# A change to a kernel

A Trainium2 kernel in Tile. Each change is traced through the code before it is run; then its result is given, and at the end why.

## The inputs

From the reference program:

~~~python
D_MODEL = 1024
BATCH = 1
SEQ = 1024
DEPTH = 1
CHUNK = 64
Q_BLOCK = 128
HEAD_DIM_A = 64
N_HEADS_A = D_MODEL // (2 * HEAD_DIM_A)
ATTN_WIDTH = N_HEADS_A * 2 * HEAD_DIM_A
ROPE_THETA = 10000.0
POOL_WINDOWS = (2, 4, 8, 16)
POOL_GROUPS = len(POOL_WINDOWS)
POOL_WIDTH = D_MODEL // 2
POOL_GROUP_DIM = POOL_WIDTH // POOL_GROUPS
N_BRANCHES = 2
IN_WIDTH = 3 * ATTN_WIDTH + POOL_WIDTH + N_BRANCHES * D_MODEL
SPLIT_POINTS = (ATTN_WIDTH, 2 * ATTN_WIDTH, 3 * ATTN_WIDTH, 3 * ATTN_WIDTH + POOL_WIDTH)
N_GROUPS = 4
EXPERTS_PER_GROUP = 8
N_EXPERTS = N_GROUPS * EXPERTS_PER_GROUP
TOP_K = 2
EXPERT_FF = D_MODEL // 2
MOE_BLOCK = 256
LN_EPS = 1e-5
RMS_EPS = 1e-5
ALPHA = (2.0 * DEPTH) ** 0.25
BETA = (8.0 * DEPTH) ** -0.25
NEG_INF = -1e30
kernel_name = 'hybrid_diffattn_pool_hmoe_deepnorm'
_first_inputs = setup_inputs
_narrow_inputs = setup_inputs
~~~

The reference program's inputs, by name, type and shape:

~~~text
x: float32 [1, 1024, 1024]
positions: int32 [1, 1024]
w_in: float32 [1, 1024, 5632]
gate_bias: float32 [1, 2048]
lam_vecs: float32 [1, 4, 64]
subln_gain: float32 [1, 128]
w_pool: float32 [1, 4, 128, 128]
pool_scale: float32 [1, 512]
w_branch_a: float32 [1, 1024, 1024]
w_branch_b: float32 [1, 512, 1024]
w_out: float32 [1, 1024, 1024]
ln1_gain: float32 [1, 1024]
ln1_bias: float32 [1, 1024]
w_router_group: float32 [1, 1024, 4]
b_router_group: float32 [1, 4]
w_router_expert: float32 [1, 1024, 32]
b_router_expert: float32 [1, 32]
w_gate_up: float32 [1, 32, 1024, 1024]
w_down: float32 [1, 32, 512, 1024]
ln2_gain: float32 [1, 1024]
ln2_bias: float32 [1, 1024]
~~~

## The kernel

This version passes the check below. Parts that the changes do not touch are left out, as marked.

~~~python
import math
from collections import deque
from contextlib import ExitStack
from functools import partial
import numpy as np
import concourse.bass as bass
import concourse.tile as tile
from concourse import mybir
F32 = mybir.dt.float32
F32R = mybir.dt.float32r
BF = mybir.dt.bfloat16
I32 = mybir.dt.int32
AF = mybir.ActivationFunctionType
OP = mybir.AluOpType
AX = mybir.AxisListType
IO = bass.IndirectOffsetOnAxis
DRAM = bass.MemoryType.DRAM
PSUM = bass.MemoryType.PSUM
T = 1024
D = 1024
NH = 8
NE = 32
CAP = 96
NBLK = -(-T // CAP)
ROWS = NBLK * CAP
MAXB = 2 * T // CAP
ALPHA = 2.0 ** 0.25
LAMBDA_INIT = 0.8 - 0.6 * math.exp(-0.3 * 0)
EPS = 1e-5
MAGIC = 1.5 * 2.0 ** 23
NEG = -1e30
BIG = 1e30
RS_BITS, RS_C, RS_K = float(0x5F1FFFF9), 2.38924456, 1 / 0.703952253
PE_N = 0.4167
LN2 = math.log(2.0)
W_BUFS = 5
NS = 15
NS2 = 9
NM = 1
M_AT = (13,)
WH_BUFS = 5
XT_BUFS = 1
HT_BUFS = 1
Y_BUFS = 2
NXG = 4
ROPE_POOL = (1,)
SQ_HI = 1
SQ_LO = 1
MEAN_LAG = 1
B = tuple(2300.0 + 550.0 * i for i in range(8))
FR = (0.5, 0.25, 0.25)
S5_LATE = ((32, "turn", 6),)
S5 = {
    1: (),
    2: ((13, "turn", 0), (15, "route", 0)),
    3: ((1, "turn", 1), (3, "route", 1), (8, "places", 0), (11, "turn", 2), (13, "place", 0), (13, "route", 2), (14, "places", 1)),
    4: ((2, "place", 1), (4, "places", 2), (10, "turn", 3), (10, "place", 2), (12, "route", 3)),
    5: ((3, "places", 3), (10, "turn", 4), (10, "place", 3), (12, "route", 4)),
    7: ((3, "places", 4), (10, "turn", 5), (10, "place", 4), (12, "route", 5), (21, "places", 5), (26, "place", 5)) + S5_LATE,
}
S5_END = (("logits", 6), ("route", 6), ("turn", 7), ("weights", 6), ("logits", 7), ("route", 7), ("places", 6), ("weights", 7), ("place", 6), ("places", 7), ("place", 7))
Y_OUT = (6, 7)
COMB = ()
M4 = 4
LN2_ORDER = tuple(range(8))
DVE_STATS = (0, 4)
LN2_LAST = 7
C_ID = 0
C_IOTA, C_FREQ, C_RCNT, C_P, C_DOWN, C_PAY, C_N = 128, 224, 225, 241, 242, 250, 314
P_GB, P_SUB, P_PS, P_N = 0, 16, 17, 21
def constants():
    c = np.zeros((128, C_N), np.float32)
    c[:, C_ID:C_ID + 128] = np.eye(128)
    c[:, C_IOTA:C_IOTA + CAP] = np.arange(CAP)
    freq = (np.float64(10000.0) ** (-np.arange(32, dtype=np.float64) * (2.0 / 64))).astype(np.float32)
    c[:, C_FREQ] = np.tile(freq, 4)
    c[:, C_RCNT:C_RCNT + 16] = 1.0 / np.arange(1, 17)
    c[:, C_P] = np.arange(128)
    c[:, C_DOWN:C_DOWN + 8] = 8 - np.arange(8)
    tok = np.arange(128)[:, None, None] + 128 * np.arange(8)[:, None]
    for i, v in ((0, tok), (1, tok), (3, tok + 1)):
        c[:, C_PAY:].reshape(128, 8, 2, 4)[..., i] = v
    return c
def table():
    t = np.zeros((NE, NBLK, CAP, 4), np.float32)
    t[..., 0] = 4 * T
    t[..., 1] = 4 * T
    return t.reshape(NE * ROWS, 4)
def body(tc, ctx, A, out):
    nc = tc.nc
    PE, ACT, DVE, POOL, SP = nc.tensor, nc.scalar, nc.vector, nc.gpsimd, nc.sync
    cp = ctx.enter_context(tc.tile_pool(name="cp", bufs=1))
    S = ctx.enter_context(tc.tile_pool(name="S", bufs=NS))
    smp = tc.tile_pool(name="sm", bufs=1)
    sm = smp.__enter__()
    dr = ctx.enter_context(tc.tile_pool(name="dr", bufs=1, space=DRAM))
    uid = [0]
    ph3 = tc.tile_pool(name="ph3", reuse_waits="tile", bufs=1)
    ph = {"ph3": ph3.__enter__()}
    def nm(s):
        uid[0] += 1
        return f"{s}{uid[0]}"
    def slot(shape, dt, name):
        return S.tile([128] + shape, dt, name=nm(name), tag="S", bufs=NS)
    def slot2(shape, dt, name):
        return ph["S2"].tile([128] + shape, dt, name=nm(name), tag="S2", bufs=NS2)
    def raw4(shape, name="raw", dt=F32):
        return sm.tile([128] + shape, dt, name=nm(name), tag="raw4", bufs=2)
    def st(shape, name="st", dt=F32):
        return sm.tile([128] + shape, dt, name=nm(name), tag="st", bufs=8)
    def os_(shape, name="os", dt=F32):
        return ph["ph3"].tile([128] + shape, dt, name=nm(name), tag="os" if len(shape) < 2 else "os2", bufs=6 if len(shape) < 2 else 1)
    def tiny(shape, name, dt=F32, bufs=2):
        return (ph["S2"] if "S2" in ph else sm).tile([128] + shape, dt, name=nm(name), tag="t_" + name, bufs=bufs)
    def r(ap):
        return ap.bitcast(F32)
    def split(hi, lo, src):
        ACT.copy(hi, src)
        DVE.tensor_sub(lo, src, r(hi))
    def rsqrt_steps(y, x, q):
        return [
            lambda: (ACT.activation(y, x.bitcast(I32), AF.Exp, scale=-0.5 * LN2 / 2 ** 23, bias=rs_b),
                     ACT.activation(q, y, AF.Square)),
            lambda: (DVE.tensor_mul(x, x, q), DVE.scalar_tensor_tensor(q, x, -4.2, x, op0=OP.add, op1=OP.mult)),
            lambda: (DVE.scalar_tensor_tensor(q, q, 7.0, x, op0=OP.add, op1=OP.mult),
                     DVE.scalar_tensor_tensor(y, q, -7.0, y, op0=OP.add, op1=OP.mult)),
        ]
    def mm3(ps, a, b, start, stop):
        PE.matmul(ps, a[0], b[0], start=start, stop=False)
        PE.matmul(ps, a[0], b[1], start=False, stop=False)
        PE.matmul(ps, a[1], b[0], start=False, stop=stop)
    cst = cp.tile([128, C_N], F32, name="cst")
    par = cp.tile([128, P_N], F32, name="par")
    ident = cst[:, C_ID:C_ID + 128]
    eps = cp.tile([128, 1], F32, name="eps")
    DVE.memset(eps, EPS)
    rs_b = cp.tile([128, 1], F32, name="rs_b")
    DVE.memset(rs_b, 0.5 * LN2 * (127 - 0.0430))
    gain8 = cp.tile([128, 1], F32, name="gain8")
    neglam = cp.tile([128, 1], F32, name="neglam")
    RQ = [dr.tile([4, 32, 6, T], F32, name=f"RQ{p}") for p in range(4)]
    RK = [dr.tile([4, 32, 4, T], F32, name=f"RK{p}") for p in range(4)]
    RV = [dr.tile([2, T, 256], F32, name=f"RV{p}") for p in range(4)]
    OT = [dr.tile([128, 2, T], F32, name=f"OT{h}") for h in range(6)]
    Z = [dr.tile([128, T], F32, name=f"Z{m}") for m in range(8)]
    G0 = [dr.tile([128, T], F32, name=f"G0{m}") for m in range(8)]
    X1 = dr.tile([T, D], F32, name="X1")
    Y = dr.tile([T, D], F32, name="Y")
    TAB = dr.tile([NE * ROWS, 4], F32, name="TAB")
    order = A["order"]
    where = {k: i for i, k in enumerate(order)}
    n_half = 2 * where["wo", 0] + W_BUFS
    raws, halves = {}, {}
    state = {"conv": 0, "fill": 0.0}
    def w_load(i):
        if i < len(order) and i not in raws:
            raws[i] = raw4([1024], "wraw")
            SP.dma_start(raws[i], A["w1"][i])
    def w_ahead(n):
        while state["conv"] < min(n, n_half):
            j = state["conv"]
            w_load(j // 2)
            t = sm.tile([128, 2, 512], F32R, name=nm("w"), tag="w", bufs=W_BUFS)
            split(t[:, 0], t[:, 1], raws[j // 2][:, 512 * (j % 2):512 * (j % 2) + 512])
            halves[j] = t
            state["conv"] = j + 1
            if j % 2:
                w_load(j // 2 + 1)
                w_load(j // 2 + 2)
    def wt(key, j):
        i = 2 * where[key] + j
        w_ahead(i + 1)
        return halves[i].rearrange("p h (a b) -> p h a b", a=2 if key[0] == "v" else 4)
    def w_done(key, j):
        i = 2 * where[key] + j
        halves.pop(i)
        w_ahead(i + 1 + W_BUFS)
    xT = []
    ps1 = tc.tile_pool(name="ps1", reuse_waits="tile", bufs=8, space=PSUM)
    p1 = ps1.__enter__()
    pu = [[p1.tile([128, 512], F32, name=f"pu{m}{h}", tag="u", bufs=8) for h in range(2)] for m in range(4)]
    tabs = slot([2, T], F32, "tabs")
    tt = slot([2, T], F32, "tt")
    pf = slot([2, T], F32, "pf")
    for k in range(8):
        xr = raw4([T], "xr")
        SP.dma_start(xr, A["xT"][k])
        ur = st([512], "ur")
        SP.dma_start(ur, A["wu"][k])
        xt = slot([2, T], F32R, "xT")
        split(xt[:, 0], xt[:, 1], xr)
        xT.append(xt)
        uh, ul = st([512], "uh", F32R), st([512], "ul", F32R)
        split(uh, ul, ur)
        for m in range(4):
            for h in range(2):
                c, t = slice(m * 128, m * 128 + 128), slice(h * 512, h * 512 + 512)
                mm3(pu[m][h], (uh[:, c], ul[:, c]), (xt[:, 0, t], xt[:, 1, t]), k == 0, k == 7)
        if k == 1:
            lam_v = st([256], "lam_v")
            ACT.dma_start(cst, A["cst"])
            ACT.dma_start(par, A["par"])
            ACT.dma_start(lam_v, bass.AP(tensor=A["lam"].tensor, offset=0, ap=[[0, 128], [1, 256]]))
            ACT.dma_start(pf[:, 1].bitcast(I32), bass.AP(tensor=A["pos"].tensor, offset=0, ap=[[0, 128], [1, T]]))
            DVE.tensor_scalar(gain8, par[:, P_SUB:P_SUB + 1], (1.0 - LAMBDA_INIT) * -5.0 / 16, None, op0=OP.mult)
    w_ahead(W_BUFS)
    uT = [slot([2, T], F32, "uT") for _ in range(2)]
    for m in range(4):
        for h in range(2):
            ACT.copy(uT[m // 2][:, m % 2, h * 512:h * 512 + 512], pu[m][h])
    ps1.__exit__(None, None, None)
    DVE.tensor_copy(pf[:, 0], pf[:, 1].bitcast(I32))
# ... lines 213 to 217 left out
    PI = 3.1415925
# ... lines 219 to 221 left out
        DVE.tensor_scalar(n, n, MAGIC, MAGIC, op0=OP.add, op1=OP.subtract)
# ... lines 223 to 238 left out
    DVE.tensor_scalar(neglam, neglam, LAMBDA_INIT, None, op0=OP.subtract)
    cosT, sinT = tabs[:, 0], tabs[:, 1]
    cur = {"f": 0}
    def F(shape, name="f"):
        n = cur["f"] = cur["f"] + 1
        settle(("f", n - cur["nF"]))
        return cur["F"].tile([128] + shape, F32, name=nm(name), tag="F", bufs=cur["nF"])
    post = deque()
    def later(f, *tags):
        post.append((f, tags))
    soon = deque()
    def tick(n=1):
        while n > 0 and (post or soon):
            if soon:
                soon.popleft()()
            else:
                post.popleft()[0]()
            n -= 1
    def settle(tag=None):
        while any(tag is None or tag in x[1] for x in post):
            tick()
# ... lines 260 to 272 left out
            def done(ps=ps, tp=tp):
                hi, lo = st([2, 256], "vh", F32R), st([2, 256], "vl", F32R)
                split(hi, lo, ps)
                for j, x in enumerate((hi, lo)):
                    SP.dma_start(RV[p][j, tp * 256:tp * 256 + 256].rearrange("(s q) c -> q s c", s=2), r(x))
            later(done, ("f", cur["f"]), ("v", p))
    def rows(ps, key, h, act, last):
        t = slice(h * 512, h * 512 + 512)
        for k in range(8):
            w = wt(key, k // 4)
            mm3(ps, (w[:, 0, k % 4], w[:, 1, k % 4]), (act[k][:, 0, t], act[k][:, 1, t]), k == 0, k == 7)
            if last and k % 4 == 3:
                w_done(key, k // 4)
            if k % 2:
                yield 6 * 512 * PE_N
    def g_qk(p, which):
        R, q = (RQ[p], True) if which == "q" else (RK[p], False)
# ... lines 290 to 296 left out
            def mulA(j, tab, pA=pA, o=o):
                o[j] = st([512], "o")
                DVE.tensor_mul(o[j], pA, tab)
# ... lines 300 to 304 left out
            def mulB(j, tab, pB=pB, o=o):
                x = st([512], "x")
                DVE.tensor_mul(x, pB, tab)
                e = POOL if j in ROPE_POOL and p else DVE
                (e.tensor_add if j else e.tensor_sub)(o[j], o[j], x)
            def out(j, o=o, t=t):
                hi, lo = st([512], "rh", F32R), st([512], "rl", F32R)
                if q:
                    ACT.activation(hi, o[j], AF.Copy, scale=0.125)
                    DVE.scalar_tensor_tensor(lo, o[j], 0.125, r(hi), op0=OP.mult, op1=OP.subtract)
                else:
                    split(hi, lo, o[j])
                for b, x in ((j, hi), (2 + j, lo)) + (((4 + j, hi),) if q else ()):
                    SP.dma_start(R[:, :, b, t].rearrange("j r t -> (j r) t"), r(x))
# ... lines 319 to 368 left out
            def done(ps=ps, t=t):
                o = st([512], "go")
                ACT.activation(o, ps, AF.Identity, bias=par[:, P_GB + m:P_GB + m + 1])
                SP.dma_start(G0[m][:, t], o)
# ... lines 373 to 386 left out
    def run(*gens):
        for g in gens:
            for _ in g:
                tick()
    def load_k(h, m):
        Kt[h, m] = ph["ph3"].tile([128, T], F32R, name=nm("K"), tag="K", bufs=3)
        POOL.dma_start(Kt[h, m], RK[h // 2][2 * (h % 2) + m].rearrange("r b t -> (r b) t"))
    def load_q(h, half):
        Qt[h, half] = slot([2, 2, 512], F32R, "Q")
        b = RQ[h // 2]
        for m in range(2):
            for o in range(2):
                POOL.dma_start(Qt[h, half][:, o, m], b[2 * (h % 2) + m, :, 2 * o:2 * o + 4, half * 512:half * 512 + 512])
    def load_v(h):
        Vt[h] = slot([2, 8, 128], F32R, "V")
        for j in range(2):
            POOL.dma_start(Vt[h][:, j], RV[h // 2][j].rearrange("(k q) c -> q k c", q=128)[:, :, (h % 2) * 128:(h % 2) * 128 + 128])
    Kt, Qt, Vt, oT = {}, {}, {}, {}
    pooled, mixed, sig = [], [], {}
    ps2 = tc.tile_pool(name="ps2", reuse_waits="tile", bufs=8, space=PSUM)
# ... lines 407 to 426 left out
    tri = cp.tile([128, 128], BF, name="tri")
    one = cp.tile([128, 128], BF, name="one")
    cum = cp.tile([128, NE], BF, name="cum")
    first = cp.tile([128, 2, NE], F32, name="first")[:CAP]
    DVE.memset(first, 0.0)
    entry = cp.tile([128, 8, 2], I32, name="entry")
    io = slot([128], F32, "io")
    POOL.iota(io, pattern=[[1, 128]], base=0, channel_multiplier=0, allow_small_or_imprecise_dtypes=True)
    DVE.tensor_scalar(tri, io, cst[:, C_P:C_P + 1], None, op0=OP.is_gt)
    mean_w = cp.tile([128, 128], F32R, name="mean_w")
# ... lines 437 to 439 left out
    ps3 = tc.tile_pool(name="ps3", reuse_waits="tile", bufs=1, space=PSUM)
# ... lines 441 to 443 left out
    def fill(ns):
        state["fill"] += ns
        while state["fill"] > 0 and fq:
            try:
                state["fill"] -= next(fq[0])
                tick()
            except StopIteration:
                fq.pop(0)
        if not fq:
            tick(2)
    done = set()
    def tracked(key, g):
        yield from g
        done.add(key)
    def need(key):
        while key not in done:
            fill(500.0)
        settle(key)
        state["fill"] = min(state["fill"], 0.0)
    Pt, stat = {}, {}
    def score(h, i, m):
        W = 128 * (i + 1)
        if m == 0:
            Pt[h, i] = [ph["ph3"].tile([128, T], F32, name=nm("P"), tag="P", bufs=5) for _ in range(2)]
# ... lines 468 to 471 left out
        ps = p3.tile([128, T], F32, name=nm("ps"), tag="S", bufs=2)
# ... lines 473 to 479 left out
    def weigh(h, i):
        W = 128 * (i + 1)
        p, st_ = Pt[h, i], stat[h, i]
        DVE.reciprocal(st_[:, 2:4], st_[:, 2:4])
        DVE.tensor_mul(st_[:, 3:4], st_[:, 3:4], neglam)
        ACT.activation(p[1][:, :W], p[1][:, :W], AF.Copy, scale=st_[:, 3:4])
        if i in COMB:
            ACT.activation(p[0][:, :W], p[0][:, :W], AF.Copy, scale=st_[:, 2:3])
    def combine(h, i):
        W = 128 * (i + 1)
        p, st_ = Pt[h, i], stat.pop((h, i))
        if i in COMB:
            POOL.tensor_add(p[0][:, :W], p[0][:, :W], p[1][:, :W])
            return
        DVE.scalar_tensor_tensor(p[0][:, :W], p[0][:, :W], st_[:, 2:3], p[1][:, :W], op0=OP.mult, op1=OP.add)
    aT = {}
    def transp(h, i, g):
        p = Pt[h, i][0]
        pr, odd = i // 2, i % 2
# ... lines 499 to 505 left out
        ps = p3.tile([128, 4, 128], F32, name=nm("tp"), tag="T", bufs=1)
# ... lines 507 to 511 left out
    def av(h, pr):
        while soon:
            tick()
        o = p3.tile([128, 2, 256], F32, name=nm("po"), tag="O", bufs=1)
# ... lines 516 to 524 left out
        def halves_():
            if SQ_HI == 0:
                POOL.tensor_copy(sq[:, 0], q)
            elif SQ_HI == 1:
                ACT.activation(sq[:, 0], o[:, 0], AF.Square)
            else:
                DVE.tensor_copy(sq[:, 0], q)
            (DVE if SQ_LO else POOL).tensor_sub(sq[:, 1], q, r(sq[:, 0]))
        def mean():
            for j in range(2):
                PE.matmul(o[:, 1], mean_w, sq[:, j], start=j == 0, stop=j == 1)
            ACT.activation(x, o[:, 1], AF.Identity, bias=eps)
        def done():
            of = os_([256], "of")
            DVE.scalar_tensor_tensor(of, o[:, 0], gain8, y, op0=OP.mult, op1=OP.mult)
            if h >= 6:
                if pr == 0:
                    oT[h] = slot([2, T], F32R, "oT")
                split(oT[h][:, 0, t], oT[h][:, 1, t], of)
            else:
                hl = [os_([256], "ohl", F32R) for _ in range(2)]
                split(hl[0], hl[1], of)
                for j in range(2):
                    SP.dma_start(OT[h][:, j, t], r(hl[j]))
        soon.extend([halves_] + [lambda: None] * MEAN_LAG + [mean] + rsqrt_steps(y, x, q) + [done])
    steps = [(h, i) for h in range(NH) for i in range(8)]
    for q in range(1, 4):
        fq += [g_qk(q, "q"), tracked(("k", q), g_qk(q, "k")), tracked(("v", q), g_v(q))]
    fq += [g_gate(m, 0) for m in range(8)]
    for s in range(-2, len(steps)):
        h, i = steps[max(s, 0)]
        b = B[i]
        if s >= 0 and h < NH - 1:
# ... lines 558 to 565 left out
            if i == 7:
                if h % 2:
                    need(("v", q))
                load_v(h + 1)
        n1 = steps[s + 1] if 0 <= s + 1 < len(steps) else None
        n2 = steps[s + 2] if 0 <= s + 2 < len(steps) else None
        if s < 0:
            score(*n2, 0)
# ... lines 574 to 600 left out
    s2 = tc.tile_pool(name="S2", reuse_waits="tile", bufs=1)
    ph["S2"] = s2.__enter__()
    mg = {}
    def load_gz(m):
        g, z = slot2([T], F32, "g"), slot2([T], F32, "gz")
        SP.dma_start(g, G0[m])
        SP.dma_start(z, Z[m])
        ACT.activation(g, g, AF.Sigmoid)
        return g, z
    def merged(m, q):
        b = 4 if q < 3 else 2
        if m % b == 0:
            mg[m // b, q] = (slot if q < 3 else slot2)([b, 2, 256], F32R, "mg")
        return mg[m // b, q][:, m % b]
    for h in range(6):
        oT[h] = slot([2, T], F32R, "oT")
        POOL.dma_start(oT[h], OT[h])
    gz = {0: load_gz(0)}
    for m in range(8):
        if m < 7:
            gz[m + 1] = load_gz(m + 1)
        if m == M4:
            ps3.__exit__(None, None, None)
            ps4 = tc.tile_pool(name="ps4", reuse_waits="tile", bufs=8, space=PSUM)
            cur.update(F=ps4.__enter__(), nF=8)
        for h in range(2):
            t = slice(h * 512, h * 512 + 512)
            if m % 3 == 0 or m >= M4:
                ps = F([512], "pa")
            else:
                if h == 0:
                    pa = p3.tile([128, T], F32, name=nm("pa"), tag="S", bufs=2)
# ... lines 633 to 645 left out
    for i in range(4, 8):
        whole[i] = slot([2, D], F32R, "wo")
        if i % 2 == 0:
            raw = slot([2, 1024], F32, "wraw")
        raws[where["wo", i]] = raw[:, i % 2]
        SP.dma_start(raw[:, i % 2], A["w1"][where["wo", i]])
    for i in range(8):
        b = where["wo", i]
        for h in range(2):
            k, n = i // 4 * 4 + i % 2 * 2 + h, i // 2 % 2
            c = slice(h * 512, h * 512 + 512)
            if i > 3:
                wo[k, n] = whole[i][:, 0, c], whole[i][:, 1, c]
                split(*wo[k, n], raws[b][:, c])
            elif 2 * b + h in halves:
                wo[k, n] = halves[2 * b + h][:, 0], halves[2 * b + h][:, 1]
            else:
                w_load(b)
                wo[k, n] = st([512], "wo", F32R), st([512], "wo", F32R)
                split(*wo[k, n], raws[b][:, c])
    lnp = [slot2([D], F32, "lnp") for _ in range(2)]
    for j in range(2):
        SP.dma_start(lnp[j], bass.AP(tensor=A["ln"].tensor, offset=j * D, ap=[[0, 128], [1, D]]))
    ps5 = tc.tile_pool(name="ps5", reuse_waits="tile", bufs=1, space=PSUM)
    p5 = ps5.__enter__()
    def layer_norm(tiny, x, bs, y, g, b):
        mv = tiny([2], "mv")
        DVE.bn_aggr(mv, bs)
        v = tiny([4], "v")
        DVE.tensor_scalar(v[:, 0:1], mv[:, 1:2], EPS, None, op0=OP.add)
        steps = rsqrt_steps(v[:, 1:2], v[:, 0:1], v[:, 2:3])
        steps[0]()
        DVE.scalar_tensor_tensor(x, x, mv[:, 0:1], g, op0=OP.subtract, op1=OP.mult)
        steps[1]()
        steps[2]()
        DVE.tensor_scalar(v[:, 1:2], v[:, 1:2], -5.0 / 16, None, op0=OP.mult)
        for c in (slice(0, 512), slice(512, 1024)):
            DVE.scalar_tensor_tensor(y[:, c], x[:, c], v[:, 1:2], b[:, c], op0=OP.mult, op1=OP.add)
    wr = ph["S2"].tile([128, 8, 36], F32, name="wr")
    br = ph["S2"].tile([128, 36], F32, name="br")
    SP.dma_start(wr, A["wr"])
    SP.dma_start(br, bass.AP(tensor=A["br"].tensor, offset=0, ap=[[0, 128], [1, 36]]))
    down8, slots = cst[:, C_DOWN:C_DOWN + 8], cst[:, C_IOTA:C_IOTA + CAP]
    scat = []
    def turned(x):
        xT1 = raw4([8, 128], "xT1")
        for g in range(2):
            px = p5.tile([128, 4, 128], F32, name=nm("px"), tag="X", bufs=2)
            for k in range(4):
                PE.transpose(px[:, k], x[:, (4 * g + k) * 128:(4 * g + k) * 128 + 128], ident)
            ACT.copy(xT1[:, 4 * g:4 * g + 4], px)
        return xT1
    def logits(xT1):
        pr = p5.tile([128, 512], F32, name=nm("pr"), tag="R", bufs=2)
        for k in range(8):
            PE.matmul(pr[:, :36], xT1[:, k], wr[:, k], start=k == 0, stop=k == 7)
        lg = tiny([36], "lg")
        DVE.tensor_add(lg, pr[:, :36], br)
        return lg, pr
    def route(j, lg, pr):
        s = tiny([16], "s")
        gm, ngm, sg = (s[:, i:i + 1] for i in range(3))
        DVE.tensor_reduce(gm, lg[:, 0:4], AX.X, OP.max)
        DVE.tensor_scalar(ngm, gm, -1.0, None, op0=OP.mult)
        eg, G = tiny([4], "eg"), tiny([4], "G")
        ACT.activation(eg, lg[:, 0:4], AF.Exp, bias=ngm, accum_out=sg)
        le, to = lg[:, 4:36].rearrange("p (g e) -> p g e", g=4), lambda v: v[:, :, None].to_broadcast([128, 4, 8])
        mx, f, oh, t = tiny([2, 4], "mx"), tiny([2, 4], "f"), tiny([2, 4, 8], "oh"), tiny([2, 4, 8], "t", bufs=1)
        tg, fg = tiny([4], "tg"), tiny([1], "fg")
        DVE.tensor_reduce(mx[:, 0], le, AX.X, OP.max)
        DVE.scalar_tensor_tensor(tg, lg[:, 0:4], gm, down8[:, :4], op0=OP.is_equal, op1=OP.mult)
        for k in range(2):
            v = t[:, k]
            DVE.tensor_tensor(v, le, to(mx[:, k]), op=OP.is_equal)
            DVE.tensor_mul(v, v, down8[:, None, :].to_broadcast([128, 4, 8]))
            if k == 0:
                DVE.tensor_reduce(fg, tg, AX.X, OP.max)
                DVE.tensor_scalar(G, tg, fg, None, op0=OP.is_equal)
            DVE.tensor_reduce(f[:, k], v, AX.X, OP.max)
            DVE.tensor_tensor(oh[:, k], v, to(f[:, k]), op=OP.is_equal)
            if k == 0:
                big = tiny([4, 8], "big", bufs=1)
                DVE.scalar_tensor_tensor(big, oh[:, 0], NEG, le, op0=OP.mult, op1=OP.add)
                le = big
                DVE.tensor_reduce(mx[:, 1], le, AX.X, OP.max)
        M = tiny([2, NE], "M")
        for k in range(2):
            DVE.tensor_tensor(M[:, k].rearrange("p (g e) -> p g e", g=4), to(G), oh[:, k], op=OP.mult)
        Ms = tiny([NE], "Ms", BF)
        DVE.tensor_add(Ms, M[:, 0], M[:, 1])
        return M, Ms, pr, s, mx, G, eg
    def weights(j, s, mx, G, eg):
        gm, ngm, sg, me, gp, m1, m2, nm1, e2, w = (s[:, i:i + 1] for i in range(10))
        eq = tiny([2, 4], "eq", bufs=1)
        for k, m in enumerate((m1, m2)):
            DVE.scalar_tensor_tensor(eq[:, k], mx[:, k], 1.0, G, op0=OP.mult, op1=OP.mult, accum_out=m)
        DVE.tensor_reduce(me, eg, AX.X, OP.max)
        DVE.reciprocal(sg, sg)
        DVE.tensor_mul(gp, me, sg)
        DVE.tensor_scalar(nm1, m1, -1.0, None, op0=OP.mult)
        ACT.activation(e2, m2, AF.Exp, bias=nm1)
        DVE.tensor_scalar(w, e2, 1.0, None, op0=OP.add)
        DVE.reciprocal(w, w)
        DVE.tensor_mul(pay[:, j, 0, 2:3], w, gp)
        DVE.tensor_mul(pay[:, j, 1, 2:3], pay[:, j, 0, 2:3], e2)
    def places(j, M, Ms, pr):
        pp = pr[:, 256:288]
        PE.matmul(pp, tri, Ms, start=True, stop=False)
        PE.matmul(pp, one, cum, start=False, stop=True)
        oh = st([2, CAP + 2 * NE], "ohr")
        at = tiny([2], "at")
        for k in range(2):
            DVE.tensor_scalar(oh[:, k, CAP:CAP + NE], M[:, k], pay[:, j, 0, 3:4], None, op0=OP.mult)
            DVE.tensor_scalar(oh[:, k, CAP + NE:], M[:, k], pay[:, j, k, 2:3], None, op0=OP.mult)
        for k in range(2):
            t = tiny([NE], "pt", bufs=1)
            DVE.scalar_tensor_tensor(t, M[:, k], 1.0, pp, op0=OP.mult, op1=OP.mult, accum_out=at[:, k:k + 1])
        for k in range(2):
            DVE.tensor_scalar(oh[:, k, :CAP], slots, at[:, k:k + 1], None, op0=OP.is_equal)
        DVE.tensor_add(cum, cum, Ms)
        return M, pr, oh, at
    def place(j, M, pr, oh, at):
        pf = pr[:CAP, 384:448]
        for k in range(2):
            PE.matmul(pf, oh[:, k, :CAP], oh[:, k, CAP:], start=k == 0, stop=k == 1)
        DVE.tensor_add(first, first, pf.rearrange("p (c e) -> p c e", c=2))
        sf = tiny([2], "sf")
        for k in range(2):
            t = tiny([NE], "pt", bufs=1)
            DVE.scalar_tensor_tensor(t, M[:, k], float(ROWS), cst[:, C_IOTA:C_IOTA + NE], op0=OP.mult, op1=OP.mult,
                                     accum_out=sf[:, k:k + 1])
        DVE.tensor_add(entry[:, j], sf, at)
    def store_rows(j):
        for k in range(2):
            q = POOL.indirect_dma_start(out=TAB, out_offset=IO(ap=entry[:, j, k:k + 1], axis=0), in_=pay[:, j, k], in_offset=None,
                                        bounds_check=NE * ROWS - 1, oob_is_err=False)
            for o in scat:
                tc.declare_no_dep(q.ins, o.ins, reason="other rows of the table")
            scat.append(q)
    tl = [{} for _ in range(8)]
    def begin(j):
        xx = tl[j]["x"] = slot2([D], F32, "xx")
        POOL.dma_start(xx, A["x"][j * 128:j * 128 + 128])
        tl[j]["w"] = [p5.tile([128, 512], F32, name=nm("pw"), tag="W", bufs=4) for _ in range(2)]
        tl[j]["s"] = tiny([12], "bs")
    def mix(j, k, n):
        t = slice((j % 2) * 128, (j % 2) * 128 + 128)
        b = 4 if j < 6 else 2
        d = mg[k // b, j // 2][:, k % b]
        mm3(tl[j]["w"][n], (d[:, 0, t], d[:, 1, t]), wo[k, n], k == 0, k == 7)
    def residual(j, n):
        c, x = slice(n * 512, n * 512 + 512), tl[j]["x"]
        DVE.scalar_tensor_tensor(x[:, c], x[:, c], ALPHA, tl[j]["w"][n], op0=OP.mult, op1=OP.add)
        DVE.bn_stats(tl[j]["s"][:, 6 * n:6 * n + 6], x[:, c])
    def norm(j):
        x = tl[j]["x"]
        layer_norm(tiny, x, tl[j]["s"], x, *lnp)
        POOL.dma_start(X1[j * 128:j * 128 + 128], x)
    def step(what, j):
        if what == "turn":
            x = tl[j]["x"]
            tl[j]["t"] = turned(x)
            y = slot2([D], F32, "yy") if j in Y_OUT else x
            POOL.tensor_scalar(y, x, ALPHA, None, op0=OP.mult)
            POOL.dma_start(Y[j * 128:j * 128 + 128], y)
        elif what == "route":
            if "l" not in tl[j]:
                tl[j]["l"] = logits(tl[j]["t"])
            tl[j]["m"] = route(j, *tl[j]["l"])
            if j < 6:
                weights(j, *tl[j]["m"][3:])
        elif what == "logits":
            tl[j]["l"] = logits(tl[j]["t"])
        elif what == "weights":
            weights(j, *tl[j]["m"][3:])
        elif what == "places":
            tl[j]["p"] = places(j, *tl[j]["m"][:3])
        else:
            place(j, *tl[j]["p"])
            if j < 6:
                store_rows(j)
    with tc.manual_schedule(engines={mybir.EngineType.PE, mybir.EngineType.Activation}):
        for group in ((0, 1), (2,), (3,), (4,), (5,), (6, 7)):
            for j in group:
                begin(j)
            todo = list(S5[group[-1]])
            i = 0
            for n in range(2):
                for j in group:
                    for k in range(8):
                        while todo and todo[0][0] <= i:
                            step(*todo.pop(0)[1:])
                        mix(j, k, n)
                        i += 1
                    if i == 32:
                        for s_ in todo:
                            step(*s_[1:])
                    residual(j, n)
                    if n:
                        norm(j)
        for what, j in S5_END:
            step(what, j)
    ps5.__exit__(None, None, None)
    s2.__exit__(None, None, None)
    smp.__exit__(None, None, None)
    mo = ctx.enter_context(tc.tile_pool(name="mo", reuse_waits="tile", bufs=1))
    p6p = tc.tile_pool(name="ps6", reuse_waits="tile", bufs=1, space=PSUM)
    p6 = p6p.__enter__()
    def mt(shape, name, dt, bufs):
        return mo.tile([128] + shape, dt, name=nm(name), tag=name, bufs=bufs)
    def rt(shape, name, dt, bufs):
        return mt(shape, name, dt, bufs)[:CAP]
    def pt(shape, name, bufs, rows=128):
        return p6.tile([128] + shape, F32, name=nm(name), tag=name, bufs=bufs)[:rows]
    def extra(shape, name, dt=F32):
        return mo.tile([128] + shape, dt, name=nm(name), tag="M", bufs=NM)
    idx = rt([2, NE], "idx", I32, 1)
    tok, wgt = first[:, 0], first[:, 1]
    def rows_at(c, pad):
        no = rt([NE], "no", F32, 3)
        DVE.tensor_scalar(no, tok, 0.0, pad, op0=OP.is_equal, op1=OP.mult)
        DVE.scalar_tensor_tensor(idx[:, c], tok, -1.0, no, op0=OP.add, op1=OP.add)
    rows_at(1, pay[:CAP, 0, 0, 3:4])
    xgs = [rt([D], f"xg{i}", F32, 1) for i in range(NXG)]
    def turn_to(n, name):
        return mt([2, n, CAP], name, F32R, {8: XT_BUFS, 4: HT_BUFS}[n])
    def transposes(src, n):
        ps = []
        for g in range(0, n, 4):
            ps.append(pt([4, CAP], "X", 3))
            for k in range(4):
                PE.transpose(ps[-1][:, k], src[:, (g + k) * 128:(g + k) * 128 + 128], ident[:CAP, :CAP])
        return ps
    def taken(t, g, p):
        split(t[:, 0, 4 * g:4 * g + 4], t[:, 1, 4 * g:4 * g + 4], p)
# ... lines 881 to 883 left out
    def ahead(n):
        while len(pieces) < min(n, len(stream)):
            i = len(pieces)
            e, c = stream[i]
            w = slot([4, 512], F32, "we") if i % (NS + NM) not in M_AT else extra([4, 512], "we")
            q = SP.dma_start(w, A["we"][expert[e], c].rearrange("p (k n) -> p k n", k=4))
            tc.keep_in_program_order(q)
            pieces[e, c] = w
# ... lines 892 to 894 left out
    def split_next():
        if state["split"] < len(parts):
            e, c, g = parts[state["split"]]
            state["split"] += 1
            ahead(stream.index((e, c)) + 1)
            h = mt([2, 2, 512], "wh", F32R, WH_BUFS)
            split(h[:, 0], h[:, 1], pieces[e, c][:, 2 * g:2 * g + 2])
            ring.append(h)
    def put(n, f, *a):
        todo.setdefault(state["used"] + n, []).append(partial(f, *a))
    def product(ps, x, c, k0):
        for g in range(2):
            h = ring.popleft()
            for i in range(2):
                k = k0 + 2 * g + i
                mm3(ps, (x[:, 0, k], x[:, 1, k]), (h[:, 0, i], h[:, 1, i]), k == 0, k == (3 if c >= 4 else 7))
            state["used"] += 1
            split_next()
            for f in todo.pop(state["used"], ()):
                f()
# ... lines 915 to 917 left out
    def gather(e):
        x = xgs[e % NXG]
        q = POOL.indirect_dma_start(out=x, out_offset=None, in_=X1, in_offset=IO(ap=idx[:, int(e < NXG), expert[e]:expert[e] + 1], axis=0),
                                bounds_check=T - 1, oob_is_err=False)
        gat.append(q)
        return x
    def gu_half(x, c):
        ps = pt([512], "gu", 3, CAP)
        product(ps, x, c, 0)
        product(ps, x, c + 1, 4)
        return ps
    def scatter(e, y):
        q = POOL.indirect_dma_start(out=Y, out_offset=IO(ap=idx[:, 0, expert[e]:expert[e] + 1], axis=0), in_=y, in_offset=None,
                                    bounds_check=T - 1, oob_is_err=False, compute_op=OP.add)
        for i, o in enumerate(ysc):
            if i % 4 != e % 4:
                tc.declare_no_dep(q.ins, o.ins, reason="another group's rows of Y")
        ysc.append(q)
    def weighted(e, y, n, d):
        ACT.activation(y[:, n * 512:n * 512 + 512], d, AF.Copy, scale=wgt[:, expert[e]:expert[e] + 1])
        if n:
            scatter(e, y)
    def down(e, hT):
        y = rt([D], "y", F32, Y_BUFS)
        for n in range(2):
            d = pt([512], "dn", 2, CAP)
            product(d, hT, 4 + n, 0)
            put(1, weighted, e, y, n, d)
    def count():
# ... lines 947 to 949 left out
        nb, end = v[:, 0:1], v[:, 1:2]
        PE.matmul(pc[:NE, 0:1], cum, one[:, 0:1], start=True, stop=True)
        yield
        DVE.tensor_scalar(nb, pc[:NE, 0:1], 1.0 / CAP, -0.5 - 0.5 / CAP, op0=OP.mult, op1=OP.add)
        DVE.tensor_scalar(nb, nb, MAGIC, MAGIC, op0=OP.add, op1=OP.subtract)
        DVE.tensor_scalar(nb, nb, 0.0, None, op0=OP.max)
        DVE.tensor_copy(b[:, 2 * NE:], nb)
        yield
        PE.matmul(pc[:NE, 1:2], tri[:NE, :NE], b[:, 2 * NE:], start=True, stop=True)
        yield
        DVE.tensor_add(end, pc[:NE, 1:2], nb)
# ... lines 961 to 963 left out
        yield
        PE.matmul(po, one[:NE, 0:1], b, start=True, stop=True)
        yield
        DVE.tensor_copy(ovi, po)
# ... lines 968 to 970 left out
    def overflow(x, ovi):
        n_more = nc.values_load(ovi[0:1, 2 * NE:], min_val=0, max_val=MAXB)
        with tc.For_i(0, n_more, 1) as i:
# ... lines 974 to 979 left out
            DVE.tensor_copy(ri, rows_[:, 0:2])
            POOL.indirect_dma_start(out=x, out_offset=None, in_=X1, in_offset=IO(ap=ri[:, 0:1], axis=0),
                                    bounds_check=T - 1, oob_is_err=False)
            def flat(src, n, name):
                t = slot([n, CAP], F32, name)
                for g in range(0, n, 4):
                    p = pt([4, CAP], "X", 3)
                    for k in range(4):
                        PE.transpose(p[:, k], src[:, (g + k) * 128:(g + k) * 128 + 128], ident[:CAP, :CAP])
                    ACT.copy(t[:, g:g + 4], p)
                return t
            def whole(ps, x, c, k0, last):
                w = slot([4, 512], F32, "we")
                SP.dma_start(w, A["we"][bass.ds(e, 1), c].rearrange("a p (k n) -> p (a k) n", k=4))
                for k in range(4):
                    PE.matmul(ps, x[:, k0 + k], w[:, k], start=k0 + k == 0, stop=k0 + k == last)
# ... lines 996 to 1018 left out
    with tc.manual_schedule(engines={mybir.EngineType.PE, mybir.EngineType.Activation, mybir.EngineType.DVE}):
# ... lines 1020 to 1025 left out
        for e in range(NE):
# ... lines 1027 to 1038 left out
            if e + 1 < NE:
                x = turn_to(8, "xT")
                for i, p in enumerate(transposes(gx.pop(e + 1), 8)):
                    if e:
                        put(1 + i, taken, x, i, p)
                    else:
                        taken(x, i, p)
            put(3 if 0 < e < NE - 1 else 1, DVE.tensor_mul, h, h, u)
            if e:
                down(e - 1, hT)
# ... lines 1049 to 1054 left out
    ov = found[-1]
    ln2 = slot([2, D], F32, "ln2")
    for j in range(2):
        SP.dma_start(ln2[:, j], bass.AP(tensor=A["ln"].tensor, offset=(2 + j) * D, ap=[[0, 128], [1, D]]))
    overflow(xgs[0], ov)
    zs = []
    for j in range(8):
        if j % 2 == 0:
            zp = slot([2, D], F32, "z")
        zs.append(zp[:, j % 2])
        SP.dma_start(zs[j], Y[j * 128:j * 128 + 128])
    ACT.activation(ln2[:, 0], ln2[:, 0], AF.Copy, scale=-5.0 / 16)
    warm = mt([1], "warm", F32, 1)
    ACT.activation(warm, eps, AF.Exp)
    os, vs = {}, {}
    def sums(j, i):
        if j not in DVE_STATS:
            v, o = vs[j], os[j // 2][:, j % 2]
            if i == 0:
                ACT.activation(o, zs[j], AF.Copy, scale=1.0 / D, accum_out=v[:, 0:1])
            else:
                ACT.activation(o, zs[j], AF.Square, bias=v[:, 0:1], scale=-1.0, accum_out=v[:, 4:5])
    def variance(j):
        z, v = zs[j], vs[j]
        var = v[:, 1:2]
        if j in DVE_STATS:
            b = mt([12], "bn", F32, 2)
            for h in range(2):
                DVE.bn_stats(b[:, 6 * h:6 * h + 6], z[:, 512 * h:512 * h + 512])
            DVE.bn_aggr(v[:, 0:2], b)
            DVE.tensor_scalar(var, var, EPS, None, op0=OP.add)
        else:
            DVE.tensor_scalar(var, v[:, 4:5], 1.0 / D, EPS, op0=OP.mult, op1=OP.add)
    def halves(j):
        n = 2 if j == LN2_LAST else 1
        return [slice(i * (D // n), (i + 1) * (D // n)) for i in range(n)]
    def first_root(j):
        v = vs[j]
        vs[j, "r"] = steps = rsqrt_steps(v[:, 2:3], v[:, 1:2], v[:, 3:4])
        steps[0]()
    def centred(j):
        DVE.scalar_tensor_tensor(zs[j], zs[j], vs[j][:, 0:1], ln2[:, 0], op0=OP.subtract, op1=OP.mult)
    def finish(j):
        o, y = os[j // 2][:, j % 2], vs[j][:, 2:3]
        for s in vs[j, "r"][1:]:
            s()
        for c in halves(j):
            DVE.scalar_tensor_tensor(o[:, c], zs[j][:, c], y, ln2[:, 1, c], op0=OP.mult, op1=OP.add)
            SP.dma_start(out[j * 128:j * 128 + 128, c], o[:, c])
    for j in range(8):
        if j % 2 == 0:
            os[j // 2] = slot([2, D], F32, "o")
        vs[j] = mt([5], "v", F32, 8)
    with tc.manual_schedule(engines={mybir.EngineType.Activation, mybir.EngineType.DVE}):
# ... lines 1109 to 1124 left out
def arrange(x, positions, w_in, gate_bias, lam_vecs, subln_gain, w_pool, pool_scale, w_branch_a, w_branch_b, w_out,
            ln1_gain, ln1_bias, w_router_group, b_router_group, w_router_expert, b_router_expert, w_gate_up, w_down,
            ln2_gain, ln2_bias):
    a = lambda v: np.asarray(v)
    x, w_in = a(x)[0], a(w_in)[0]
    blocks, order = [], []
    def add(key, w):
        order.append(key)
        blocks.append(np.ascontiguousarray(w).reshape(128, 1024))
    def cols(w, c):
        return w[:, c].reshape(-1, 128, len(c)).transpose(1, 0, 2)
    r32 = np.arange(32)
    def qk(p, which):
        base = 0 if which == "q" else 1024
        for j in range(2):
            c = np.concatenate([base + (2 * p + m // 2) * 128 + (m % 2) * 64 + 32 * j + r32 for m in range(4)])
            add(("qk", p, which, j), cols(w_in, c))
    def v(p):
        w = cols(w_in, 2048 + p * 256 + np.arange(256))
        for j in range(2):
            add(("v", p, j), w[:, 4 * j:4 * j + 4])
    def gate(col, m):
        add(("g", col, m), cols(w_in, 3584 + col * 1024 + m * 128 + np.arange(128)))
    v(0)
    qk(0, "q")
    qk(0, "k")
    wp = a(w_pool)[0].transpose(1, 0, 2).reshape(128, 512)
    add(("wp", 0), np.concatenate([wp, np.zeros_like(wp)], 1))
    wb, wa, wo = a(w_branch_b)[0], a(w_branch_a)[0], a(w_out)[0]
    for m in range(8):
        gate(1, m)
        if m % 2 == 0:
            add(("wb", m // 2), np.stack([cols(wb, (m + i) * 128 + np.arange(128)) for i in range(2)], 1))
    for p in range(1, 4):
        qk(p, "q")
        qk(p, "k")
        v(p)
    for m in range(8):
        gate(0, m)
    for m in range(8):
        add(("wa", m), cols(wa, m * 128 + np.arange(128)))
    for k0 in (0, 4):
        for n in range(2):
            w = cols(wo, n * 512 + np.arange(512))
            for k in (k0, k0 + 2):
                add(("wo", k0 + 2 * n + k // 2 % 2), w[:, k:k + 2])
    par = np.zeros((128, P_N), np.float32)
    par[:, P_GB:P_GB + 16] = a(gate_bias)[0].reshape(16, 128).T
    par[:, P_SUB] = a(subln_gain)[0]
    par[:, P_PS:P_PS + 4] = a(pool_scale)[0].reshape(4, 128).T
    br = np.concatenate([a(b_router_group)[0], a(b_router_expert)[0]])[None]
    wr = np.concatenate([a(w_router_group)[0], a(w_router_expert)[0]], 1).reshape(8, 128, 36).transpose(1, 0, 2)
    gu, dn = a(w_gate_up)[0], a(w_down)[0]
    gu = gu.reshape(NE, 2, 4, 128, 2, 512).transpose(0, 4, 1, 3, 2, 5).reshape(NE, 4, 128, 2048)
    dn = dn.reshape(NE, 4, 128, 2, 512).transpose(0, 3, 2, 1, 4).reshape(NE, 2, 128, 2048)
    return dict(
        x=np.ascontiguousarray(x), xT=np.ascontiguousarray(x.T).reshape(8, 128, T), pos=a(positions).reshape(1, T),
        wu=np.ascontiguousarray(w_in[:, 3072:3584]).reshape(8, 128, 512), w1=np.stack(blocks), par=par,
        lam=a(lam_vecs).reshape(1, 256), cst=constants(), tab=table(), wr=np.ascontiguousarray(wr), br=br,
        ln=np.stack([a(ln1_gain)[0], a(ln1_bias)[0], a(ln2_gain)[0], a(ln2_bias)[0]]),
        we=np.concatenate([gu, dn], 1),
    ), order
def kernel(**inputs):
    import concourse.bacc as bacc
    from concourse.bass_utils import run_bass_kernel_spmd
    nc = bacc.Bacc("TRN2", target_bir_lowering=False, num_devices=1)
    arrays, order = arrange(**inputs)
    A, feed = {"order": order}, {}
    for name, a in arrays.items():
        feed[f"in_{name}_dram"] = a
        A[name] = nc.dram_tensor(f"in_{name}_dram", a.shape, mybir.dt.from_np(a.dtype), kind="ExternalInput").ap()
    out = nc.dram_tensor("out_0_dram", (T, D), F32, kind="ExternalOutput").ap()
    with tile.TileContext(nc) as tc, ExitStack() as ctx:
        body(tc, ctx, A, out)
    res = run_bass_kernel_spmd(nc, [feed], core_ids=[0])
    return res.results[0]["out_0_dram"].reshape(1, T, D)
~~~

## The check

Each version is built for the chip and then run in the instruction-level simulator with its race detector on. The run must end, and the outputs must be finite and agree with the reference within bounds. A version can fail by a data race, a semaphore race, a deadlock, NaN or inf, wrong values, a read of memory that it has not written, or a refusal by the build. The simulator fills memory that was never written with NaN and refuses most reads of bytes that still belong to an earlier tile. Tile gives a tile its slot at its first write; tiles of one tag take their slots in the order in which the code first writes them, while other ready work may be reordered; a deadlock over slots is found when the kernel is built.

## Change 1, to the kernel above

~~~diff
--- before.py
+++ after.py
@@ -49,16 +49,16 @@
 MEAN_LAG = 1
 B = tuple(2300.0 + 550.0 * i for i in range(8))
 FR = (0.5, 0.25, 0.25)
-S5_LATE = ((32, "turn", 6),)
 S5 = {
-    1: (),
-    2: ((13, "turn", 0), (15, "route", 0)),
-    3: ((1, "turn", 1), (3, "route", 1), (8, "places", 0), (11, "turn", 2), (13, "place", 0), (13, "route", 2), (14, "places", 1)),
-    4: ((2, "place", 1), (4, "places", 2), (10, "turn", 3), (10, "place", 2), (12, "route", 3)),
-    5: ((3, "places", 3), (10, "turn", 4), (10, "place", 3), (12, "route", 4)),
-    7: ((3, "places", 4), (10, "turn", 5), (10, "place", 4), (12, "route", 5), (21, "places", 5), (26, "place", 5)) + S5_LATE,
+    1: ((8, "router", 0),),
+    2: ((3, "turn", 0), (5, "turn", 1), (8, "route", 0), (11, "route", 1)),
+    3: ((2, "places", 0), (3, "turn", 2), (6, "route", 2), (6, "place", 0), (9, "places", 1), (13, "place", 1), (15, "places", 2)),
+    4: ((3, "turn", 3), (5, "place", 2), (6, "route", 3), (15, "places", 3)),
+    5: ((3, "turn", 4), (5, "place", 3), (6, "route", 4), (15, "places", 4)),
+    6: ((3, "turn", 5), (5, "place", 4), (6, "route", 5), (15, "places", 5)),
+    7: ((3, "turn", 6), (5, "place", 5), (6, "route", 6), (10, "half", 7), (15, "places", 6)),
 }
-S5_END = (("logits", 6), ("route", 6), ("turn", 7), ("weights", 6), ("logits", 7), ("route", 7), ("places", 6), ("weights", 7), ("place", 6), ("places", 7), ("place", 7))
+S5_END = (("turn", 7), ("place", 6), ("logits", 7), ("norm", 7), ("route", 7), ("places", 7), ("weights", 7), ("place", 7))
 Y_OUT = (6, 7)
 COMB = ()
 M4 = 4
@@ -67,7 +67,7 @@
 LN2_LAST = 7
 C_ID = 0
 C_IOTA, C_FREQ, C_RCNT, C_P, C_DOWN, C_PAY, C_N = 128, 224, 225, 241, 242, 250, 314
-P_GB, P_SUB, P_PS, P_N = 0, 16, 17, 21
+P_GB, P_SUB, P_PS, P_LN, P_N = 0, 16, 17, 21, 37
 def constants():
     c = np.zeros((128, C_N), np.float32)
     c[:, C_ID:C_ID + 128] = np.eye(128)
@@ -668,39 +668,44 @@
         SP.dma_start(lnp[j], bass.AP(tensor=A["ln"].tensor, offset=j * D, ap=[[0, 128], [1, D]]))
     ps5 = tc.tile_pool(name="ps5", reuse_waits="tile", bufs=1, space=PSUM)
     p5 = ps5.__enter__()
-    def layer_norm(tiny, x, bs, y, g, b):
-        mv = tiny([2], "mv")
-        DVE.bn_aggr(mv, bs)
-        v = tiny([4], "v")
-        DVE.tensor_scalar(v[:, 0:1], mv[:, 1:2], EPS, None, op0=OP.add)
-        steps = rsqrt_steps(v[:, 1:2], v[:, 0:1], v[:, 2:3])
-        steps[0]()
-        DVE.scalar_tensor_tensor(x, x, mv[:, 0:1], g, op0=OP.subtract, op1=OP.mult)
-        steps[1]()
-        steps[2]()
-        DVE.tensor_scalar(v[:, 1:2], v[:, 1:2], -5.0 / 16, None, op0=OP.mult)
-        for c in (slice(0, 512), slice(512, 1024)):
-            DVE.scalar_tensor_tensor(y[:, c], x[:, c], v[:, 1:2], b[:, c], op0=OP.mult, op1=OP.add)
+    ACT.activation(lnp[0], lnp[0], AF.Copy, scale=-5.0 / 16)
     wr = ph["S2"].tile([128, 8, 36], F32, name="wr")
     br = ph["S2"].tile([128, 36], F32, name="br")
+    wc = ph["S2"].tile([128, 36], F32, name="wc")
     SP.dma_start(wr, A["wr"])
     SP.dma_start(br, bass.AP(tensor=A["br"].tensor, offset=0, ap=[[0, 128], [1, 36]]))
+    wgb = slot([704], F32, "wgb")
+    w72, ones = wgb[:, :576].rearrange("p (k n) -> p k n", k=8), wgb[:, 576:]
+    POOL.memset(ones, 1.0)
+    for k in range(8):
+        g, b = (par[:, P_LN + 8 * i + k:P_LN + 8 * i + k + 1] for i in range(2))
+        POOL.tensor_scalar(w72[:, k, :36], wr[:, k], g, 5.0 / 16, op0=OP.mult, op1=OP.mult)
+        POOL.tensor_scalar(w72[:, k, 36:], wr[:, k], b, None, op0=OP.mult)
+    POOL.tensor_copy(wr, w72[:, :, :36])
+    def router():
+        pr = p5.tile([128, 512], F32, name=nm("pr"), tag="R", bufs=2)
+        for k in range(8):
+            PE.matmul(pr[:, :72], ones, w72[:, k], start=k == 0, stop=k == 7)
+        DVE.tensor_copy(wc, pr[:, :36])
+        DVE.tensor_add(br, br, pr[:, 36:72])
     down8, slots = cst[:, C_DOWN:C_DOWN + 8], cst[:, C_IOTA:C_IOTA + CAP]
     scat = []
-    def turned(x):
-        xT1 = raw4([8, 128], "xT1")
-        for g in range(2):
-            px = p5.tile([128, 4, 128], F32, name=nm("px"), tag="X", bufs=2)
-            for k in range(4):
-                PE.transpose(px[:, k], x[:, (4 * g + k) * 128:(4 * g + k) * 128 + 128], ident)
-            ACT.copy(xT1[:, 4 * g:4 * g + 4], px)
-        return xT1
-    def logits(xT1):
+    def turn(j, g):
+        x = tl[j]["x"]
+        if "t" not in tl[j]:
+            tl[j]["t"] = raw4([8, 128], "xT1")
+        px = p5.tile([128, 4, 128], F32, name=nm("px"), tag="X", bufs=2)
+        for k in range(4):
+            PE.transpose(px[:, k], x[:, (4 * g + k) * 128:(4 * g + k) * 128 + 128], ident)
+        ACT.copy(tl[j]["t"][:, 4 * g:4 * g + 4], px)
+    def logits(j):
         pr = p5.tile([128, 512], F32, name=nm("pr"), tag="R", bufs=2)
         for k in range(8):
-            PE.matmul(pr[:, :36], xT1[:, k], wr[:, k], start=k == 0, stop=k == 7)
+            PE.matmul(pr[:, :36], tl[j]["t"][:, k], wr[:, k], start=k == 0, stop=k == 7)
         lg = tiny([36], "lg")
-        DVE.tensor_add(lg, pr[:, :36], br)
+        mean, root = tl[j]["r"]
+        DVE.scalar_tensor_tensor(lg, wc, mean, pr[:, :36], op0=OP.mult, op1=OP.subtract)
+        DVE.scalar_tensor_tensor(lg, lg, root, br, op0=OP.mult, op1=OP.add)
         return lg, pr
     def route(j, lg, pr):
         s = tiny([16], "s")
@@ -797,25 +802,43 @@
         c, x = slice(n * 512, n * 512 + 512), tl[j]["x"]
         DVE.scalar_tensor_tensor(x[:, c], x[:, c], ALPHA, tl[j]["w"][n], op0=OP.mult, op1=OP.add)
         DVE.bn_stats(tl[j]["s"][:, 6 * n:6 * n + 6], x[:, c])
+    def stats(j):
+        mv, v = tiny([2], "mv"), tiny([3], "v")
+        DVE.bn_aggr(mv, tl[j]["s"])
+        DVE.tensor_scalar(v[:, 0:1], mv[:, 1:2], EPS, None, op0=OP.add)
+        for s_ in rsqrt_steps(v[:, 1:2], v[:, 0:1], v[:, 2:3]):
+            s_()
+        tl[j]["r"] = mv[:, 0:1], v[:, 1:2]
     def norm(j):
         x = tl[j]["x"]
-        layer_norm(tiny, x, tl[j]["s"], x, *lnp)
+        mean, root = tl[j]["r"]
+        DVE.scalar_tensor_tensor(x, x, mean, lnp[0], op0=OP.subtract, op1=OP.mult)
+        for c in (slice(0, 512), slice(512, 1024)):
+            DVE.scalar_tensor_tensor(x[:, c], x[:, c], root, lnp[1][:, c], op0=OP.mult, op1=OP.add)
         POOL.dma_start(X1[j * 128:j * 128 + 128], x)
+        y = slot2([D], F32, "yy") if j in Y_OUT else x
+        POOL.tensor_scalar(y, x, ALPHA, None, op0=OP.mult)
+        POOL.dma_start(Y[j * 128:j * 128 + 128], y)
     def step(what, j):
-        if what == "turn":
-            x = tl[j]["x"]
-            tl[j]["t"] = turned(x)
-            y = slot2([D], F32, "yy") if j in Y_OUT else x
-            POOL.tensor_scalar(y, x, ALPHA, None, op0=OP.mult)
-            POOL.dma_start(Y[j * 128:j * 128 + 128], y)
+        if what == "router":
+            router()
+        elif what == "half":
+            turn(j, 0)
+        elif what == "turn":
+            for g in range(int(j == 7), 2):
+                turn(j, g)
+            if j < 7:
+                norm(j)
+        elif what == "norm":
+            norm(j)
         elif what == "route":
             if "l" not in tl[j]:
-                tl[j]["l"] = logits(tl[j]["t"])
+                tl[j]["l"] = logits(j)
             tl[j]["m"] = route(j, *tl[j]["l"])
-            if j < 6:
+            if j < 7:
                 weights(j, *tl[j]["m"][3:])
         elif what == "logits":
-            tl[j]["l"] = logits(tl[j]["t"])
+            tl[j]["l"] = logits(j)
         elif what == "weights":
             weights(j, *tl[j]["m"][3:])
         elif what == "places":
@@ -825,7 +848,7 @@
             if j < 6:
                 store_rows(j)
     with tc.manual_schedule(engines={mybir.EngineType.PE, mybir.EngineType.Activation}):
-        for group in ((0, 1), (2,), (3,), (4,), (5,), (6, 7)):
+        for group in ((0, 1), (2,), (3,), (4,), (5,), (6,), (7,)):
             for j in group:
                 begin(j)
             todo = list(S5[group[-1]])
@@ -842,7 +865,7 @@
                             step(*s_[1:])
                     residual(j, n)
                     if n:
-                        norm(j)
+                        stats(j)
         for what, j in S5_END:
             step(what, j)
     ps5.__exit__(None, None, None)
@@ -1171,6 +1194,8 @@
     par = np.zeros((128, P_N), np.float32)
     par[:, P_GB:P_GB + 16] = a(gate_bias)[0].reshape(16, 128).T
     par[:, P_SUB] = a(subln_gain)[0]
+    for i, v in enumerate((ln1_gain, ln1_bias)):
+        par[:, P_LN + 8 * i:P_LN + 8 * i + 8] = a(v)[0].reshape(8, 128).T
     par[:, P_PS:P_PS + 4] = a(pool_scale)[0].reshape(4, 128).T
     br = np.concatenate([a(b_router_group)[0], a(b_router_expert)[0]])[None]
     wr = np.concatenate([a(w_router_group)[0], a(w_router_expert)[0]], 1).reshape(8, 128, 36).transpose(1, 0, 2)
~~~

### Trace

1. The hunks, in order.
- S5/S5_END: new step timetable for PE and ACT; group 6 is split off from 7, and new step names `router`, `half`, `norm` appear.
- `P_LN`, `P_N` 21 to 37: 16 more columns of `par`.
- `layer_norm` goes; `lnp[0]` is scaled by ACT; new `wc` in S2; new `wgb` in pool S; POOL builds `w72` and rewrites `wr`; `router()` takes a PSUM tile of tag R.
- `turned` becomes `turn(j, g)`; `logits(j)` works on the unnormalised x.
- `stats`, `norm`, `step`: mean and root are kept in tiles `mv` and `v`; the x update and the Y store move into `norm`.
- The groups become seven; `norm(j)` after the last residual becomes `stats(j)`.
- `arrange`: fills the `par` columns.

2. Arithmetic of the root. Does dropping the line that multiplied by -5/16 break the sign? The old code scaled `v[:, 1:2]` by -5/16 after `rsqrt_steps`, so the raw root is -16/5 times 1/sqrt. The new norm computes (x - mean) * (gain * -5/16) * root + bias, as `lnp[0]` now carries -5/16. The factors cancel.

3. Arithmetic of the logits. `w72[:, k, :36]` = wr * gain * 5/16, copied over `wr`. `logits` forms wc*mean - x@W', then times root plus br. That is -(x - mean)·W·gain·5/16 times -16/5 rs, which gives the positive right value. `wc` comes from an all-ones stationary operand: each output row is the column sum over 128 partitions and 8 k, broadcast to 128 rows. The second half gives sum(wr*bias), added to `br`. `w72[:, k, 36:]` reads `wr` before `POOL.tensor_copy(wr, ...)` in POOL code order, and Tile tracks the overlap.

4. `par` layout. `reshape(8, 128).T` puts gain[128k+p] at par[p, 21+k] and bias at 29+k; the last index is 36, within `P_N` = 37. `wr[p, k]` is row 128k+p, so the indices match. Rebinding `v` in `arrange` comes after the printed calls `v(0)` and `v(p)`; no printed line calls it later. Both gain and bias are read from SBUF by POOL, which is legal since neither operand is in PSUM.

5. Pool S: can `wgb` find one of 15 slots? Live after the branch merge: 6 of `mg` (q < 3, two of 4 blocks each), 4 `whole`, 2 `wraw`, 12 in all, so `wgb` is the 13th once the `oT` tiles go; their readers do not depend on `wgb`. Lines 633 to 645 are left out, but nothing printed blocks it. The slot is large enough: 704 floats against 2048.

6. S2 with 9 slots: `mg` for q = 3 takes 4, `lnp` 2, leaving 3 for `xx` and `yy`. Group 1 uses xx0, xx1; group 2 xx2; `begin(3)` needs xx0, whose last reader is the Y store in `norm(0)`, called from ("turn", 0) in group 2, earlier in code. In group 7, x6 and x7 are live and yy6 is the third; x5's stores are issued in group 6. Then yy7 takes what x6 or yy6 leaves. No cycle here.

7. The half turn. `(10, "half", 7)` runs in group 7 at i = 10, after `residual(7, 0)` at i = 8; columns 0:512 are therefore written before the transposes. `("turn", 7)` does g = 1 in S5_END after residual(7, 1). `raw4` has bufs=2: xT1 of 6 and of 7 coexist, and xT1 of 6 is read at route 6 before. That closes.

8. PSUM tag R, `bufs=2`. X 2 + R 2 + W 4 fills all 8 banks, so R has exactly two slots. A `pr` from `logits(j)` is kept until `place(j)`, which writes `pf = pr[:CAP, 384:448]` with PE and reads it with DVE. The allocations in code order:
- group 1, i = 8: the router tile, slot a; freed once DVE has read it into `wc` and `br`.
- group 2, i = 8: route 0, pr0 in slot b.
- group 2, i = 11: route 1, pr1 in slot a, which the router's DVE reads release.
- group 3: places 0 at i = 2 writes pr0[256:288]; turn 2 at 3; at i = 6 the list is `(6, "route", 2), (6, "place", 0)`.

9. Is pr2's slot free at that point? `while todo and todo[0][0] <= i` pops in list order, so route 2 comes first. `"l" not in tl[2]`, hence `logits(2)` runs and its first matmul is pr2's first write. Slot b still belongs to pr0, which `place(0)` accesses later; slot a belongs to pr1, which `places(1)` at i = 9 and `place(1)` at i = 13 access later. Neither can be released before pr2's matmul in the order of the code.

10. Could PE run place 0's matmul first? The block stands under `tc.manual_schedule(engines={PE, Activation})`, so PE keeps code order: pr2's matmuls precede `PE.matmul(pf, oh..., ...)` of place 0. pr2 waits for the release of pr0, the release of pr0 waits for that later PE matmul and its DVE add. That is a closed cycle on one engine. DVE being free to reorder does not help, because the missing accessor is a PE instruction.

11. Comparison with the old timetable: `(13, "place", 0), (13, "route", 2)` put place 0 first, and place 1 came at i = 2 of group 4 before route 3 at 12. The old end held pr6 and pr7 only, after place 5. So two slots always sufficed there.

12. Remaining R orders: group 4 has place 2 at 5 before route 3 at 6, with place 1 already in group 3; groups 5, 6 and 7 put place 3, 4, 5 before route 4, 5, 6. S5_END has place 6 before logits 7. Only route 2 against place 0 is inverted.

13. Tiny tags, `bufs=2`. `M` of route 2 also needs M0, which `place(0)` reads on DVE; this is a second hold of the same pair of steps. `mv` and `v` of stats 2 come at the end of group 2, after norm 0 and norm 1 and the logits of route 0 and route 1, which also read them, were issued, so they close.

14. Weighing. Values and layouts agree, and the S and S2 slots suffice. The R tag needs three live tiles with two slots, in an order that manual scheduling fixes for PE, so the cycle is certain on every schedule. The forecast is that building the kernel stops with a slot deadlock at the first matmul of `logits(2)`, before any run.

Verdict before the run: it deadlocks (chance of passing: 4 in 100).

### Result

The version deadlocked.

~~~text
DeadlockException: Deadlock detected!
Tile pr1434_8630 (needed by I-8631, InstMatmult from kernel.py::704) is waiting for a slot of tag 'R' of pool 'ps5' (bufs=2); all of that tag's slots are held by pr1391_8425, pr1406_8490.
Tile xx1527_9134 (needed by I-9135, InstDMACopy from kernel.py::793) is waiting for a slot of tag 'S2' of pool 'S2' (bufs=9); all of that tag's slots are held by lnp1365_8177, lnp1366_8178, mg1287_7593, mg1304_7746, mg1326_7908, mg1345_8063, xx1423_8573, xx1465_8790, xx1496_8962.
If the tiles on a line above must be live at the same time, raise bufs= for their tag or give some of them another tag.
  line 1222, in kernel: with tile.TileContext(nc) as tc, ExitStack() as ctx:
~~~

## Trying a fix

Steps 8 to 10 found this fault: `pr1434_8630` is pr2, and its holders `pr1391_8425` and `pr1406_8490` are pr0 and pr1. `xx1527_9134`, the x tile of `begin(6)`, waits downstream. A repair must issue place 0 before route 2.

~~~diff
--- before.py
+++ after.py
@@ -53,5 +53,5 @@
     1: ((8, "router", 0),),
     2: ((3, "turn", 0), (5, "turn", 1), (8, "route", 0), (11, "route", 1)),
-    3: ((2, "places", 0), (3, "turn", 2), (6, "route", 2), (6, "place", 0), (9, "places", 1), (13, "place", 1), (15, "places", 2)),
+    3: ((2, "places", 0), (3, "turn", 2), (6, "place", 0), (6, "route", 2), (9, "places", 1), (13, "place", 1), (15, "places", 2)),
     4: ((3, "turn", 3), (5, "place", 2), (6, "route", 3), (15, "places", 3)),
     5: ((3, "turn", 4), (5, "place", 3), (6, "route", 4), (15, "places", 4)),
~~~

After the swap `place(0)` makes the last accesses to pr0 and M0 before route 2 needs their slots; its inputs come from `places(0)` at i = 2. No later R, M, `mv`, `xT1` or S2 request precedes its release. Left-out lines on the `wgb` slot, and router choices that could flip because the logits now subtract the mean after the product, remain as risks. They seem smaller than the gain. Chance of passing: 86 in 100.

The patched version gave wrong values.

~~~text
output 0 (1, 1024, 1024): relative error 4.345e-02 (under 2e-2 is asked for); farthest at (0, 1005, 173): 2.492384910583496 for 4.71541690826416
~~~

### A second try, on top of the first

The first deadlock is gone and its cause stood; the build now ends, and a second fault that it hid shows. The farthest element is token 1005, in block 7 (896 to 1023). `S5_END` of the change runs ("places", 7) before ("weights", 7). `places` copies `pay[:, j, k, 2:3]` times `M[:, k]` into `oh[:, k, CAP + NE:]`, which `place` sums into `first[:, 1]`, later `wgt`. Only `weights` writes that column, and `constants()` leaves it 0. Tile keeps the read ahead of the later write, so block 7 enters `wgt` with weight 0 and its expert outputs vanish from Y. The old list had weights 7 before places 7; blocks 0 to 6 weigh inside "route". A repair must run weights 7 first; swapping the two entries leaves the rest of the timetable alone.

~~~diff
--- before.py
+++ after.py
@@ -59,5 +59,5 @@
     7: ((3, "turn", 6), (5, "place", 5), (6, "route", 6), (10, "half", 7), (15, "places", 6)),
 }
-S5_END = (("turn", 7), ("place", 6), ("logits", 7), ("norm", 7), ("route", 7), ("places", 7), ("weights", 7), ("place", 7))
+S5_END = (("turn", 7), ("place", 6), ("logits", 7), ("norm", 7), ("route", 7), ("weights", 7), ("places", 7), ("place", 7))
 Y_OUT = (6, 7)
 COMB = ()
~~~

With `weights(7)` first, `places(7)` reads the two written weights and block 7 gets its expert terms, as blocks 0 to 6 do. `weights` needs only what `route(7)` returned and takes no R tile, so the slot orders stay closed. The remaining risk is a router choice flipped by the rearranged logits, or a value fault in left-out lines; one block of eight without experts fits an error of 4.3e-2. Chance of passing: 91 in 100.

The patched version passed the check.

The run confirms both orders: the first swap alone removed the deadlock, and the second alone then removed the wrong values. The patched version was not run on a chip. It cures both faults and gives up nothing of the change but two orders. "Only `weights` writes that column" rests on the left-out setup of `pay`. "Its expert outputs vanish from Y" is too wide: `first` takes only the places below `CAP`, and the table rows of blocks 6 and 7, whose storing is not in the printed lines, may carry the weights for later places. "A repair must issue place 0 before route 2" is too strong: `bufs=1` for X and `bufs=3` for R also fit 8 banks, untried.

## Why change 1 failed

`tc.manual_schedule` names PE, so PE keeps code order, and a slot whose last user is a later PE matmul cannot come free for an earlier one. The deadlock message agrees with that rule; the source of `tc.manual_schedule` is not printed. The old timetable protected these lines by listing place 0 before route 2 and weights 7 before places 7.

The second rule is one of values: Tile orders a read against a write as the code lists them, so a step listed before the step that fills its operand reads the earlier contents, where that operand was already written before, with no error from the build.

On a chip. The build stops while the instructions are being ordered, so no program exists and nothing reaches a chip.

The trace in hindsight. The forecast was right, and by the right cause: steps 8 to 10, where R's two slots met PE's fixed order, decided it. Step 12's recount of the later groups holds.

Step 14 is false in "Values and layouts agree": the order at the end of `S5_END` gave wrong values once the deadlock was gone. Payload column 2 is likely zero at that read, as `constants()` leaves it; the setup of `pay` is left out, so this is inferred. The patched version does not have this fault.

Step 13's second hold, M0 under tag `t_M`, is not a second cycle on the printed code: `place` 0 reads M0 on DVE, which this `tc.manual_schedule` does not name, so those reads may go ahead of the write of the third `M`. Step 5 left lines unseen; the patched version built and passed, so `wgb` found its slot.

To carry over. When a step timetable for a manually scheduled engine is rewritten, count the live tiles of each tag at every new first write in list order, and also check that each step still follows the step whose data it reads.
